# A change to a kernel

A Trainium2 kernel in raw Bass. Each change is traced through the code before it is run; then its result is given, and at the end why.

## The inputs

From the reference program:

~~~python
D_MODEL = 1024
BATCH = 1
SEQ = 256
DEPTH = 2
HEAD_DIM = 64
ROPE_THETA = 500000.0
ROPE_DIM = HEAD_DIM // 4
NORM_EPS = 1e-6
Q_BLOCK = 128
NEG = -1e30
D_FF = 4 * D_MODEL
A_HEADS = 4
A_NOPE = HEAD_DIM - ROPE_DIM
A_VDIM = HEAD_DIM
A_KV_RANK = 128
IDX_HEADS = 4
IDX_DIM = 32
IDX_ROPE = IDX_DIM // 4
DSA_TOPK = 256
B_WIDTH = 256
S5_GROUP = 16
S5_GROUPS = B_WIDTH // S5_GROUP
S5_STATE = 64
S5_DT_MIN = 1e-3
S5_DT_MAX = 1e-1
C_HEADS = 8
C_KV_HEADS = 2
C_GROUP = C_HEADS // C_KV_HEADS
CMP_BLOCK = 32
CMP_STRIDE = 16
SEL_BLOCK = 64
SEL_TOPN = 16
SEL_FORCE = 1e9
WINDOW = 512
D_MIX = A_HEADS * A_VDIM + B_WIDTH + C_HEADS * HEAD_DIM
IN_SIZES = (
    A_HEADS * HEAD_DIM,
    A_KV_RANK,
    ROPE_DIM,
    IDX_HEADS * IDX_DIM,
    IDX_DIM,
    IDX_HEADS,
    B_WIDTH,
    C_HEADS * HEAD_DIM,
    6 * C_KV_HEADS * HEAD_DIM,
    3 * C_HEADS,
)
N_IN = sum(IN_SIZES)
kernel_name = "hybrid_dsa_s5_nsa_parallel_heads"
~~~

The reference program's inputs, by name, type and shape:

~~~text
x: float32 [1, 256, 1024]
positions: int32 [1, 256]
ln1_g: float32 [2, 1024]
w_in: float32 [2, 1024, 2124]
kv_norm_g: float32 [2, 128]
w_uk: float32 [2, 128, 4, 48]
w_uv: float32 [2, 128, 4, 64]
s5_lambda_re: float32 [2, 16, 64]
s5_lambda_im: float32 [2, 16, 64]
s5_log_step: float32 [2, 16]
s5_b_re: float32 [2, 16, 64, 16]
s5_b_im: float32 [2, 16, 64, 16]
s5_c_re: float32 [2, 16, 16, 64]
s5_c_im: float32 [2, 16, 16, 64]
s5_d: float32 [2, 16, 16]
s5_glu_w: float32 [2, 256, 256]
s5_glu_b: float32 [2, 256]
cmp_pos_k: float32 [2, 32, 64]
cmp_pos_v: float32 [2, 32, 64]
cmp_k_w1: float32 [2, 2048, 64]
cmp_k_w2: float32 [2, 64, 64]
cmp_v_w1: float32 [2, 2048, 64]
cmp_v_w2: float32 [2, 64, 64]
gain_a: float32 [2, 256]
gain_b: float32 [2, 256]
gain_c: float32 [2, 512]
w_out: float32 [2, 1024, 1024]
ln2_g: float32 [2, 1024]
w_up: float32 [2, 1024, 4096]
w_down: float32 [2, 4096, 1024]
final_g: float32 [1024]
~~~

## The kernel

This version passes the check below. Parts that the changes do not touch are left out, as marked.

~~~python
from contextlib import ExitStack
import numpy as np
import concourse.bass as bass
from concourse import mybir
F32 = mybir.dt.float32
F32R = mybir.dt.float32r
I32 = mybir.dt.int32
ALU = mybir.AluOpType
ACT = mybir.ActivationFunctionType
AX = mybir.AxisListType
PART = 128
D_MODEL = 1024
SEQ = 256
DEPTH = 2
TT = SEQ // PART
KB = D_MODEL // PART
D_FF = 4 * D_MODEL
EPS = 1e-6
NEG = -1e30
HD = 64
# ... lines 21 to 28 left out
PAIRS = S5_G // 2
# ... lines 30 to 50 left out
RING = 4
PIECE = 1024
TILES = [(O_CQ - 512, 512), (0, O_CQ - 512), (O_CQ, 512), (O_KC, 512), (O_KC + 512, N_IN - O_KC - 512)]
P_IN = 4 * len(TILES)
P_OUT = 8
CHUNK = 512
CHUNKS = D_FF // CHUNK
PIECES = P_IN + P_OUT + 8 * CHUNKS
# ... lines 59 to 77 left out
    def __init__(self, sem, per, seed=0):
        self.sem, self.per, self.seed, self.made = sem, per, seed, 0
    def by(self, ins, n=1):
        ins.then_inc(self.sem, n)
        self.made += n
        return ins
    def at(self, layer, k):
        return layer * self.per + (self.seed + k)
class Steps:
    def __init__(self, eng, sem):
        self.eng, self.sem, self.n = eng, sem, 0
    def __call__(self, ins, wait=True):
# ... lines 90 to 95 left out
def trunk(nc, x_in, positions, ln1_g, w_in, kv_norm_g, w_uk, w_uv, s5_lambda_re, s5_lambda_im,
# ... lines 97 to 100 left out
    with ctx:
        def sb(name, shape, dt=F32):
            return ctx.enter_context(nc.sbuf_tensor(name, shape, dt))
        def sig(name, per, seed=0):
            return Signal(ctx.enter_context(nc.semaphore(name)), per, seed)
        with ExitStack() as split:
            h_hi, h_lo, z_hi, z_lo = (split.enter_context(nc.sbuf_tensor(name, shape, F32R)) for name, shape in (
                ("h_hi", [PART, KB, SEQ]), ("h_lo", [PART, KB, SEQ]),
                ("z_hi", [PART, 2, 4, SEQ]), ("z_lo", [PART, 2, 4, SEQ])))
# ... lines 110 to 124 left out
        x = sb("x", [PART, TT, D_MODEL])
        raw = sb("raw", [PART, RING, PIECE])
        w_hi = sb("w_hi", [PART, RING, PIECE], F32R)
        w_lo = sb("w_lo", [PART, RING, PIECE], F32R)
        proj = sb("proj", [PART, TT, N_IN])
        projf = proj[:].rearrange("p t n -> p (t n)")
        z_relu = projf[:, 0:4 * SEQ]
        z_sq = projf[:, 4 * SEQ:8 * SEQ]
        o_sq = projf[:, 0:KB * SEQ].rearrange("p (k t) -> p k t", k=KB)
# ... lines 134 to 143 left out
        half_neg = sb("half_neg", [PART, 8])
# ... lines 145 to 154 left out
        vcol = sb("vcol", [PART, DEPTH, 85])
# ... lines 156 to 159 left out
        vrow_a = proj[0:40, 1, 0:DEPTH * PART].rearrange("p (l n) -> p l n", l=DEPTH)
        vrow_b = proj[0:45, 1, DEPTH * PART:2 * DEPTH * PART].rearrange("p (l n) -> p l n", l=DEPTH)
        step_rows = proj[32:40, 1, 2 * DEPTH * PART:2 * DEPTH * PART + 2 * DEPTH].rearrange("p (l g) -> p l g", l=DEPTH)
# ... lines 163 to 168 left out
        sp = sb("sp", [PART, 24, PAIRS])
# ... lines 170 to 176 left out
        ct = sb("ct", [PART, DEPTH, 2, PAIRS, 16])
        tab_zone = sb("tab_zone", [PART, 8 * SEQ])
        cqr = tab_zone[:, 0:TT * C_HEADS * HD].rearrange("p (t n) -> p t n", t=TT)
        kvc = tab_zone[:, 5 * SEQ:8 * SEQ].rearrange("p (v g n) -> p v g n", v=2, g=C_KV + 1)
        bp = tab_zone[:].rearrange("p (j i s h) -> p j i s h", j=PAIRS, i=2, s=CQ)
# ... lines 182 to 186 left out
        r1 = sb("r1", [PART, TT])
        r2 = sb("r2", [PART, TT])
# ... lines 189 to 204 left out
        cpos = sb("cpos", [PART, 1])
        gvr = sb("gvr", [PART, C_HEADS, 16])
        kbd = sb("kbd", [PART, C_KV, 16])
        w2d = sb("w2d", [PART, PART])
        pc, pc2 = (cprob[:, i, :].rearrange("p (t h n) -> p t h n", t=TT, h=C_HEADS)
                   for i in range(2))
# ... lines 211 to 216 stand in the diff
        gate = sb("gate", [PART, TT, 3 * C_HEADS])
        isc = dtmp[:, 3, 0:384]
        top8 = sb("top8", [PART, 16])
        abias = isc
        ex = tab_zone[:, 0:4 * 384].rearrange("p (b n) -> p b n", b=4)
        sc = sc_zone[:].rearrange("p (b n) -> p b n", b=4)
# ... lines 223 to 230 left out
        rk_hbm = [nc.dram_tensor(f"rk_hbm{i}", (16, S5_G, PART), F32).ap() for i in range(DEPTH)]
        pb = [ctx.enter_context(nc.psum_tensor(f"pb{i}", [PART, 512], F32)) for i in range(8)]
# ... lines 233 to 240 left out
        raw_in = [sig(f"raw_in{i}", landed(PIECES - RING + i)) for i in range(RING)]
        hi_made = sig("hi_made", PIECES)
        lo_made = sig("lo_made", PIECES, RING)
        used = sig("used", PIECES, RING)
        x_new = sig("x_new", 16, 3)
# ... lines 246 to 253 left out
        craw_in = [sig(f"craw_in{i}", 0) for i in range(DEPTH)]
# ... lines 255 to 259 left out
        fg_in = sig("fg_in", 0)
# ... lines 261 to 265 left out
        uc_in = [sig(f"uc_in{i}", 0) for i in range(DEPTH)]
# ... lines 267 to 276 left out
        rk_out = [sig(f"rk_out{i}", 0) for i in range(DEPTH)]
        tk_in = [sig(f"tk_in{i}", 0) for i in range(DEPTH)]
# ... lines 279 to 337 left out
        c_open = sig("c_open", 4)
        relu_sb = sig("relu_sb", CHUNKS)
        zsq_sb = sig("zsq_sb", CHUNKS)
        zhi_sb = sig("zhi_sb", CHUNKS)
        zlo_sb = sig("zlo_sb", CHUNKS)
        down_ps = sig("down_ps", 1)
# ... lines 344 to 350 stand in the diff
        p_steps = ctx.enter_context(nc.semaphore("p_steps"))
        pairs = [("C", br, b) for br in range(2) for b in range(4)] + [("A", 0, b) for b in range(2)]
        C_PAIRS = C_HEADS
        HI_OUT = (1, 3, 5, 6)
        def load_b(eng, lyr, s):
            for i, bsrc in enumerate((s5_b_re, s5_b_im)):
                eng.dma_start(braw[:, i], bsrc[lyr].rearrange("(j g) p h -> (g p) j h", g=2)).then_inc(s.sem, 16)
        def load_c(eng, lyr):
            for i, csrc in enumerate((s5_c_re, s5_c_im)):
# ... lines 360 to 377 left out
        def load_params(eng, lyr, s, parts=("rows", "k", "v")):
            loads = []
            def ld(dst, src):
                loads.append(eng.dma_start(dst, src).then_inc(s.sem, 16))
# ... lines 382 to 384 left out
                ld(glw[:], s5_glu_w[lyr].rearrange("(k p) n -> p k n", p=PART))
            for i, (a, b) in enumerate(((cmp_k_w1, cmp_k_w2), (cmp_v_w1, cmp_v_w2))):
                if "kv"[i] in parts:
                    ld(w1[:, i], a[lyr].rearrange("(q p) e -> p q e", p=PART))
                    for d in range(2 - i):
                        ld((w2d if i == 0 else w2)[HD * i:HD * i + HD, HD * d:HD * d + HD], b[lyr])
# ... lines 391 to 396 stand in the diff
        def xT_rows(k, stage):
            bank = (0, 1, 2, 3)[k // 2] if stage == 0 else (4, 7, 5, 6)[k // 2]
            return pb[bank][:, (k % 2) * SEQ:(k % 2 + 1) * SEQ]
        def out_rows(k):
            src = {0: pb[4], 1: yg, 2: pb[5], 3: pb[6]}[k // 2]
            return src[:, (k % 2) * SEQ:(k % 2 + 1) * SEQ]
# ... lines 403 to 406 left out
        def _(sp):
            sp.dma_start(pos_i[:], positions.rearrange("o (t p) -> p (o t)", p=PART)).then_inc(pos_loaded.sem, 16)
            sp.dma_start(step_rows, s5_log_step.rearrange("l (j g) -> j l g", g=2)).then_inc(step_row.sem, 16)
            sp.dma_start(vrow_a[0:8], ln1_g.rearrange("l (k p) -> k l p", p=PART)).then_inc(rows_a.sem, 16)
            sp.dma_start(vrow_a[8:16], s5_lambda_re.rearrange("l (j g) p -> j l (g p)", g=2)).then_inc(rows_a.sem, 16)
            sp.dma_start(vrow_a[16:24], s5_lambda_im.rearrange("l (j g) p -> j l (g p)", g=2)).then_inc(rows_a.sem, 16)
            sp.dma_start(vrow_a[24:32], ln2_g.rearrange("l (k p) -> k l p", p=PART)).then_inc(rows_a.sem, 16)
            def first_pieces(lyr, before):
                c0, w = TILES[0]
                for q in range(RING):
                    before(q)
                    raw_in[q].by(sp.dma_start(raw[:, q, 0:2 * w].rearrange("p (k n) -> p k n", k=2),
# ... lines 419 to 421 left out
            for g in range(C_KV):
                sp.dma_start(vrow_b[4:8, :, HD * g:HD * g + HD],
                             gain_c.rearrange("l (g j d) -> g j l d", g=C_KV, d=HD)[g]).then_inc(rows_b.sem, 16)
            for r, src in ((0, gain_a), (2, gain_b), (8, kv_norm_g), (9, s5_glu_b)):
                n = src.shape[1] // PART
                sp.dma_start(vrow_b[r:r + n], src.rearrange("l (k p) -> k l p", p=PART)).then_inc(rows_b.sem, 16)
            sp.dma_start(vrow_b[11:13], s5_d.rearrange("l (k g) h -> k l (g h)", k=2)).then_inc(rows_b.sem, 16)
            for r, src in ((13, cmp_pos_k), (29, cmp_pos_v)):
                sp.dma_start(vrow_b[r:r + 16], src.rearrange("l (q r) d -> q l (r d)", r=2)).then_inc(rows_b.sem, 16)
            load_c(sp, 0)
            load_params(sp, 0, params0, ("rows",))
            for L in range(DEPTH):
                def piece(n, dst, src):
                    sp.wait_ge(lo_made.sem, lo_made.at(L, n + 1 - RING))
                    raw_in[n % RING].by(sp.dma_start(dst, src), 16)
# ... lines 437 to 444 left out
                wo_c = w_out[L, D_MODEL - C_HEADS * HD:D_MODEL].rearrange("(g j d) n -> d g j n", g=C_KV, d=HD)
                for half, _, qs, _ in OUT:
                    for q in qs:
                        dst = raw[:, n % RING, :].rearrange("p (k n) -> p k n", k=2)
                        if q < 2:
                            piece(n, dst, wo_l[:, 2 * q:2 * q + 2, half * 512:half * 512 + 512])
                        else:
                            for g in range(C_KV):
                                piece(n, dst[HD * g:HD * g + HD], wo_c[:, g, 2 * q - 4:2 * q - 2, half * 512:half * 512 + 512])
                        n += 1
                        if L == 0 and n == 22:
                            lags_out(sp, L)
                        if L == 0 and n == 24:
                            lags_in(sp, L)
                        if n == 24:
                            sp.wait_ge(y_g.sem, y_g.at(L, 1))
                            for g in range(4):
                                sp.dma_start(ytok[:, :, 64 * g:64 * g + 64],
# ... lines 463 to 474 left out
                for c in range(1, CHUNKS):
                    up(c)
                    down(c - 1)
                    if L == DEPTH - 1 and c == 1:
                        sp.dma_start(fg, final_g.rearrange("(o d) -> o d", o=1).to_broadcast([PART, D_MODEL])).then_inc(fg_in.sem, 16)
# ... lines 480 to 488 stand in the diff
            step = Steps(pool, p_steps)
            step(pool.memset(ident[:], 0.0))
            def select(t, pattern, op, fill, base, mul):
                step(pool.affine_select(out=t, in_=t, compare_op=op, fill=fill, base=base,
                                        pattern=pattern, channel_multiplier=mul))
# ... lines 494 to 500 left out
            def tt(o, a, b, op, wait=True):
                step(pool.tensor_tensor(o, a, b, op), wait)
            def ts(o, a, s1, s2, op0, op1=ALU.bypass):
                pool.nop(nofuse=True)
                step(pool.tensor_scalar(o, a, s1, s2, op0, op1) if s2 is not None
                     else pool.tensor_scalar(o, a, s1, None, op0))
# ... lines 507 to 516 left out
            def prep(occ):
                lr, li = lam[0][:, occ], lam[1][:, occ]
                S = lambda i: sp[:, i, :]
# ... lines 520 to 522 left out
                ts(S(3), S(2), 1.0 / PI2, MAGIC, ALU.mult, ALU.add)
                ts(S(3), S(3), -MAGIC, None, ALU.add)
                for c in (C1, C2, C3):
                    ts(S(4), S(3), c, None, ALU.mult)
                    tt(S(2), S(2), S(4), ALU.subtract)
                ts(S(2), S(2), 3.1415925, -3.1415925, ALU.min, ALU.max)
                ts(S(4), S(2), PI2 / 4, PI2, ALU.is_gt, ALU.mult)
                ts(S(3), S(2), PI2 / 4, None, ALU.add)
# ... lines 531 to 534 left out
            def prep_rest(occ):
                lr, li = lam[0][:, occ], lam[1][:, occ]
                S = lambda i: sp[:, i, :]
# ... lines 538 to 540 left out
                ts(S(11), S(11), -1.0, None, ALU.add)
# ... lines 542 to 563 left out
            def prep_powers(occ):
                S = lambda i: sp[:, i, :]
# ... lines 566 to 572 left out
                for n in (1, 2, 4):
# ... lines 574 to 576 left out
                    if occ == 0 and n == 2:
                        rstd(0, 1, r1[:], stat[:, 0:2], D_MODEL)
# ... lines 579 to 614 left out
            def rstd(L, k, o, ss, n, scale=1.0):
                pool.wait_ge(sq_sum.sem, sq_sum.at(L, k))
                w = o.shape[1]
                mean = pst[:, 4 * (k - 1):4 * (k - 1) + w]
                ts(mean, ss, scale / n, EPS, ALU.mult, ALU.add)
                r_made.by(pool.tensor_tensor(o, mean, half_neg[:, 0:w], ALU.pow))
# ... lines 621 to 639 left out
            for L in range(DEPTH):
# ... lines 641 to 652 left out
                def lo_out(n):
                    pool.wait_ge(lo_made.sem, lo_made.at(L, n))
                    pool.wait_ge(hi_made.sem, hi_made.at(L, n + 1))
                    lo_made.by(pool.tensor_tensor(w_lo[:, n % RING, :], raw[:, n % RING, :],
                                                  w_hi[:, n % RING, :].bitcast(F32), ALU.subtract))
                for p in range(UNITS):
# ... lines 659 to 661 left out
                    for m in range(2):
                        i = 2 * (p % 2) + m
                        for t, (a, b) in enumerate(((0, PART), (PART, 384))):
# ... lines 665 to 681 left out
                step(add_squares(slice(4, 6), slice(6, 8)))
# ... lines 683 to 687 left out
                rstd(L, 5, r2[:], stat[:, 10:12], D_MODEL)
                if L < DEPTH - 1:
# ... lines 690 to 693 left out
                    prep(L + 1)
                    prep_powers(L + 1)
                    prep_rest(L + 1)
                    prep_near(L + 1)
                    prep_outputs(L + 1)
                    pool.wait_ge(prep_r.sem, prep_r.at(L + 1, 1))
# ... lines 700 to 711 stand in the diff
            def s5_exp(occ):
                step_s5.by(act.activation(sp[:, 0, :], lam[2][:, occ], ACT.Exp))
                act.wait_ge(lrs_s5.sem, lrs_s5.at(occ, 1))
                mag_s5.by(act.activation(sp[:, 1, :], sp[:, 21, :], ACT.Exp))
            def s5_trig(occ):
                act.wait_ge(den_s5.sem, den_s5.at(occ, 1))
                step(act.activation(sp[:, 8, :], sp[:, 2, :], ACT.Sin))
                trig_s5.by(act.activation(sp[:, 9, :], sp[:, 3, :], ACT.Sin))
            def h_parts(L, stage, gains, ks=range(KB)):
                for k in ks:
                    act.wait_ge(xT_ps.sem, xT_ps.at(L, (4 if stage == 2 else 0) + k // 2 + 1))
                    h_hi_made.by(act.activation(h_hi[:, k, :], xT_rows(k, stage),
                                                ACT.Copy, scale=gains[:, k:k + 1]))
            def hi(L, n):
                act.wait_ge(raw_in[n % RING].sem, raw_in[n % RING].at(L, landed(n)))
                act.wait_ge(used.sem, used.at(L, n + 1 - RING))
                hi_made.by(act.activation(w_hi[:, n % RING, 0:width(n)], raw[:, n % RING, 0:width(n)], ACT.Copy))
            def sums(L, c, s):
                for t in range(TT):
                    m = act.activation(projf[:, 0:D_MODEL], x[:, t, :], ACT.Square, accum_out=stat[:, c + t:c + t + 1])
# ... lines 732 to 734 left out
            for b in range(4):
                cols = slice(b * SEQ, (b + 1) * SEQ)
# ... lines 737 to 740 left out
            step(act.activation(sp[:, 23, :], half_neg[:], ACT.Exp))
            def vectors(i, src, a, b):
                act.wait_ge(vec_ps.sem, i)
                vec_sb.by(act.activation(vcol[:, :, a:b], src[:, 0:DEPTH * (b - a)].rearrange("p (l n) -> p l n", l=DEPTH),
                                         ACT.Copy))
            vectors(1, pb[6], 0, 40)
            act.wait_ge(vec_sb.sem, 1)
            for L in range(DEPTH):
                if L == 0:
                    step_s5.by(act.activation(sp[:, 0, :], lam[2][:, 0], ACT.Exp))
                for n in range(4):
# ... lines 752 to 754 left out
                    if L == 0 and n == 0:
                        act.wait_ge(lrs_s5.sem, lrs_s5.at(0, 1))
                        mag_s5.by(act.activation(sp[:, 1, :], sp[:, 21, :], ACT.Exp))
                    if L:
                        h_parts(L, 0, g1[:, L], (2 * n, 2 * n + 1))
                def c_table(lyr, bank):
                    act.wait_ge(ct_ps.sem, ct_ps.at(lyr, 1))
                    for g in range(2):
                        for i in range(2):
                            m = act.activation(
                                ct[64 * g:64 * g + 64, lyr, i].rearrange("p (a j) h -> p a j h", a=2),
                                pb[bank][64 * g:64 * g + 64, i * SEQ:(i + 1) * SEQ]
                                .rearrange("p (a j g h) -> p g a j h", a=2, j=4, g=2)[:, g], ACT.Copy, scale=1.0 - 2 * i)
# ... lines 768 to 783 left out
                if L == 0:
                    step(act.activation(sp[:, 23, :], half_neg[:], ACT.Tanh))
                def tile_out(i):
                    c0, w = TILES[i]
                    act.wait_ge(used.sem, used.at(L, 4 * i + 4))
                    for t in range(TT):
                        src = pb[4 + 2 * (i % 2) + t][:, 0:w]
                        dst = proj[:, t, c0:c0 + w]
                        if c0 == O_CQ:
                            src = src.rearrange("p (g j d) -> p g j d", g=2, d=HD)
                            dst = dst.rearrange("p (j g d) -> p g j d", g=2, d=HD)
                        m = act.activation(dst, src, ACT.Copy, scale=r1[:, t:t + 1])
# ... lines 796 to 808 left out
                step(act.activation(iqT, pb[3][:, 0:SEQ], ACT.Copy), False)
                ix_sb.by(act.activation(ikT, pb[3][:, SEQ:2 * SEQ], ACT.Copy))
                tile_out(1)
                act.wait_ge(tile_sb.sem, tile_sb.at(L, 2))
                for t in range(TT):
                    m = act.activation(cn[:, t, :], proj[:, t, O_CKV:O_CKV + A_RANK], ACT.Square,
                                       accum_out=stat[:, 2 + t:3 + t])
# ... lines 816 to 820 left out
                for h in range(I_HEADS):
                    act.wait_ge(is_ps.sem, is_ps.at(L, h + 1))
                    rel_sb.by(act.activation(rel[:, h, :], pb[h][:, 0:384], ACT.Relu, scale=I_DIM ** -0.5))
                act.wait_ge(uc_in[L].sem, 16 * 8)
                uc_sb.by(act.activation(up_.rearrange("p l (s h) -> p l s h", s=CQ),
                                        uc.rearrange("p s (l h) -> p l s h", l=4), ACT.Copy))
# ... lines 827 to 909 left out
                gate_in.by(act.activation(gate[:], proj[:, :, O_GT:O_GT + 24], ACT.Tanh, scale=0.5))
                a_values()
                def split(first, count):
                    for k in K_ORDER[first:first + count]:
                        m = act.activation(o_sq[:, k, :], out_rows(k), ACT.Square)
# ... lines 915 to 918 left out
                    for k in K_ORDER[first:first + count]:
                        h_hi_made.by(act.activation(h_hi[:, k, :], out_rows(k), ACT.Copy, scale=gm[:, L, k:k + 1]))
                D = int(L == 0)
                for p in range(UNITS + 2):
                    if p < UNITS:
# ... lines 924 to 926 left out
                        for m in range(2):
                            i = 2 * (p % 2) + m
                            for t, (a, b) in enumerate(((0, PART), (PART, 384))):
                                w = act.activation(ex[:, i, a:b], sc[:, i, a:b], ACT.Exp, scale=-1.0,
                                                   bias=nmx[:, i, t:t + 1], accum_out=sm[:, i, t:t + 1])
# ... lines 932 to 934 left out
                    if p >= 2:
# ... lines 936 to 941 left out
                        for m in range(2):
                            w = act.activation(pT[:, 2 * (v % 2) + m, :], pb[2 + m][:, 0:384], ACT.Copy)
# ... lines 944 to 948 left out
                    if p == 1:
# ... lines 950 to 953 left out
                        tanh_c.by(act.activation(gt[:, 2, :], gt[:, 1, :], ACT.Tanh, scale=GELU_A))
                    if p == 2:
                        cq_turned(1)
                    if p == 4 and L < DEPTH - 1:
# ... lines 958 to 960 left out
                    if p == 2:
                        act.wait_ge(y_ps.sem, y_ps.at(L, 1))
                        y_sq.by(act.activation(yt, pb[7][:], ACT.Square, scale=0.044715 ** 0.5))
                    if p == 3:
                        act.wait_ge(y_in.sem, y_in.at(L, 1))
                        y_th.by(act.activation(y2, y2, ACT.Tanh, scale=GELU_A))
# ... lines 967 to 969 left out
                    if p == 7 + D:
                        act.wait_ge(pcT_ps.sem, pcT_ps.at(L, 1))
                        pcT_sb.by(act.activation(pcT[:], pb[4][:, 0:SEQ], ACT.Copy))
                    if p == 6:
                        act.wait_ge(yk_ps.sem, yk_ps.at(L, 1))
                        yk_sb.by(act.activation(yg, pb[7][:], ACT.Copy))
                        yk_half.by(act.activation(yt, pb[7][:], ACT.Copy, scale=0.25))
                    if p == 8:
                        act.wait_ge(glu_ps.sem, glu_ps.at(L, 1))
                        for k in range(2):
                            m = act.activation(pb[7][:, k * SEQ:(k + 1) * SEQ], pb[7][:, k * SEQ:(k + 1) * SEQ],
                                               ACT.Tanh, scale=0.25, bias=glb[:, L, k:k + 1])
# ... lines 982 to 994 left out
                for n in range(24, P_UP0 + 4):
                    if n in (25, 27):
# ... lines 997 to 999 left out
                        sq_sum.by(act.activation(stat[:, a:b], pb[7][:, a:b], ACT.Copy))
# ... lines 1001 to 1003 left out
                def relu(c):
                    par = c % 2
                    act.wait_ge(used.sem, used.at(L, up_at(c) + 4))
# ... lines 1007 to 1012 left out
                    zhi_sb.by(act.activation(z_hi[:, par].rearrange("p f t -> p (f t)"), z_sq, ACT.Copy))
# ... lines 1014 to 1020 left out
                for c in range(2, CHUNKS):
                    if L < DEPTH - 1 and c == 2:
                        s5_exp(L + 1)
                    if L < DEPTH - 1 and c == 3:
                        s5_trig(L + 1)
                        step(act.activation(sp[:, 23, :], half_neg[:], ACT.Tanh))
                    for n in range(up_at(c), up_at(c) + 8):
                        hi(L, n)
# ... lines 1029 to 1042 stand in the diff
            def tt(o, a, b, op, wait=True):
                step(dve.tensor_tensor(o, a, b, op), wait)
            def ts(o, a, s1, s2, op0, op1=ALU.bypass, wait=True):
                step(dve.tensor_scalar(o, a, s1, s2, op0, op1) if s2 is not None
                     else dve.tensor_scalar(o, a, s1, None, op0), wait)
            def stt(o, a, s, b, op0, op1):
                return dve.scalar_tensor_tensor(out=o, in0=a, scalar=s, in1=b, op0=op0, op1=op1)
            dve.memset(nmx[:], 0.0).then_inc(lo_made.sem, RING)
            for t, v in ((half_neg, -0.5), (cmask, 0.0), (mask8, 1.0), (mhalf, 1.0), (mquart, 1.0),
# ... lines 1052 to 1057 left out
            step_put.by(dve.tensor_copy(vrow_a[32:40].rearrange("p l (g n) -> p l g n", g=2),
                                        step_rows.unsqueeze(3).to_broadcast([8, DEPTH, 2, HD])))
# ... lines 1060 to 1065 left out
            ts(ang3[:], ang[:], 1.0 / PI2, MAGIC, ALU.mult, ALU.add)
            ts(ang3[:], ang3[:], -MAGIC, None, ALU.add)
            for c in (C1, C2, C3):
                ts(ang2[:], ang3[:], c, None, ALU.mult)
                tt(ang[:], ang[:], ang2[:], ALU.subtract)
            ts(ang[:], ang[:], 3.1415925, -3.1415925, ALU.min, ALU.max)
            ts(ang2[:], ang[:], PI2 / 4, PI2, ALU.is_gt, ALU.mult)
            ts(ang3[:], ang[:], PI2 / 4, None, ALU.add)
# ... lines 1074 to 1076 left out
            def turn():
# ... lines 1078 to 1085 left out
                for cos_t, sin_t, a, n in ((rc, rs, 0, HALF), (ric, ris, HALF, I_HALF)):
                    for d in range(2):
                        step(dve.tensor_copy(cos_t[:, :, d * n:(d + 1) * n], ang[:, :, a:a + n]))
                    ts(sin_t[:, :, 0:n], ang2[:, :, a:a + n], -1.0, None, ALU.mult)
                    step(dve.tensor_copy(sin_t[:, :, n:2 * n], ang2[:, :, a:a + n]))
            def den(occ):
                dve.wait_ge(den_s5.sem, den_s5.at(occ, 1))
                rden_s5.by(dve.reciprocal(sp[:, 10, :], sp[:, 7, :]))
# ... lines 1094 to 1104 left out
            for L in range(DEPTH):
                def lo(n):
                    dve.wait_ge(hi_made.sem, hi_made.at(L, n + 1))
                    lo_made.by(dve.tensor_tensor(w_lo[:, n % RING, 0:width(n)], raw[:, n % RING, 0:width(n)],
                                                 w_hi[:, n % RING, 0:width(n)].bitcast(F32), ALU.subtract))
                def h_rest(base, gains, src_of, order=range(KB), first=0, count=KB):
                    for i in range(first, first + count):
                        k = order[i]
                        dve.wait_ge(h_hi_made.sem, h_hi_made.at(L, base + (i | 1) + 1))
                        h_lo_made.by(stt(h_lo[:, k, :], src_of(k), gains[:, k:k + 1],
# ... lines 1115 to 1125 left out
                if L == 0:
# ... lines 1127 to 1129 left out
                    dve.memset(cf[:], 0.0).then_inc(x_new.sem, 3)
# ... lines 1131 to 1134 left out
                ts(glb[:, L], glb[:, L], 0.5, None, ALU.mult)
# ... lines 1136 to 1237 left out
                def index_sum():
                    for h in range(I_HEADS):
                        dve.wait_ge(rel_sb.sem, rel_sb.at(L, h + 1))
                        for t, (a, b) in enumerate(((0, PART), (PART, 384))):
                            if h == 0:
                                ts(isc[:, a:b], rel[:, 0, a:b], cs[:, 3, 4 * t:4 * t + 1], None, ALU.mult, wait=t == 1)
# ... lines 1244 to 1270 left out
                def c_open1():
# ... lines 1272 to 1275 left out
                    ts(x1, c1, cpos[:], None, ALU.add, wait=False)
# ... lines 1277 to 1347 left out
                for p in range(UNITS + 2):
                    if p < UNITS:
# ... lines 1350 to 1356 left out
                        for m in range(2):
                            i = 2 * (p % 2) + m
                            for t, (a, b) in enumerate(((0, PART), (PART, 384))):
# ... lines 1360 to 1365 left out
                    if 1 <= p <= UNITS:
                        v = p - 1
                        kind, br, b = pairs[v]
                        both = slice(2 * (v % 2), 2 * (v % 2) + 2)
# ... lines 1370 to 1385 left out
                for s, (half, g, _, banks) in enumerate(OUT):
                    dve.wait_ge(used.sem, used.at(L, OUT_DONE[s]))
                    if g == 0:
                        dve.wait_ge(r_made.sem, r_made.at(L, 4))
                    if half in last:
                        dve.wait_ge(x_new.sem, x_new.at(L, 2 * last[half] + 2))
                    for t in range(TT):
                        dst = x[:, t, half * 512:(half + 1) * 512]
                        x_new.by(stt(dst, pb[banks[t]][:], rg[:, 2 * g + t:2 * g + t + 1], dst,
# ... lines 1395 to 1399 left out
                def square(c):
# ... lines 1401 to 1406 left out
                    zlo_sb.by(dve.tensor_tensor(z_lo[:, par].rearrange("p f t -> p (f t)"), z_sq,
                                                z_hi[:, par].rearrange("p f t -> p (f t)").bitcast(F32), ALU.subtract))
# ... lines 1409 to 1414 left out
                for c in range(2, CHUNKS):
                    if L < DEPTH - 1 and c == 3:
# ... lines 1417 to 1420 left out
                for n in range(down_at(CHUNKS - 1), PIECES):
                    lo(n)
                dve.wait_ge(r_made.sem, r_made.at(L, 5))
                tt(r2[:], r2[:], r2[:], ALU.mult)
                if L < DEPTH - 1:
                    for half in range(2):
                        if half == 0:
                            dve.wait_ge(down_ps.sem, down_ps.at(L, 1))
                        else:
                            dve.wait_ge(used.sem, used.at(L, PIECES))
# ... lines 1431 to 1454 stand in the diff
            pe.wait_ge(ident_made.sem, 1)
            def mm(o, l, r, start, stop):
                return pe.matmul(o, l, r, start=start, stop=stop, skip_group_check=True)
            def mm3(o, lh, ll, rh, rl, start, stop):
                mm(o, lh, rh, start, False)
                mm(o, ll, rh, False, False)
                return mm(o, lh, rl, False, stop)
            def first_vectors():
                pe.wait_ge(rows_a.sem, 16 * 4)
                pe.wait_ge(step_put.sem, 1)
                for lyr in range(DEPTH):
                    m = pe.transpose(pb[6][:, lyr * 40:lyr * 40 + 40], vrow_a[:, lyr, :], ident[0:40, 0:40])
                vec_ps.by(m)
            for L in range(DEPTH):
                def ready(n):
                    pe.wait_ge(lo_made.sem, lo_made.at(L, n + 1))
                def transpose_x(k_new, stage):
                    for b in range(4):
                        if L == 0 and stage == 0:
                            pe.wait_ge(x_loaded[b].sem, 16)
                        elif b % 2 == 0:
                            pe.wait_ge(x_new.sem, x_new.at(L, k_new - 2 + b))
# ... lines 1477 to 1484 left out
                def tile(i, after={}):
# ... lines 1486 to 1488 left out
                    for q in range(4):
                        n = 4 * i + q
                        ready(n)
                        if i == 0:
                            pe.wait_ge(h_lo_made.sem, h_lo_made.at(L, 2 * q + 2))
                        for kk in range(2):
                            k = 2 * q + kk
                            for t in range(TT):
                                o = pb[4 + 2 * (i % 2) + t][:, 0:w]
                                tok = slice(t * PART, (t + 1) * PART)
                                m = mm3(o, h_hi[:, k, tok], h_lo[:, k, tok], w_hi[:, n % RING, kk * w:(kk + 1) * w],
                                        w_lo[:, n % RING, kk * w:(kk + 1) * w],
                                        k == 0, k == KB - 1)
                        used.by(m)
# ... lines 1503 to 1512 left out
                if L == 0:
                    pe.wait_ge(rows_b.sem, 16 * 9)
                    for lyr in range(DEPTH):
# ... lines 1516 to 1556 left out
                def turned(bank, a, srcs):
                    for src in srcs:
                        for t in range(TT):
                            m = pe.transpose(bank[:, a:a + PART], src[:, t], ident[:])
# ... lines 1561 to 1722 left out
                def out_piece(n, half, q, banks, start, stop):
                    ready(n)
                    for kk in range(2):
                        k = 2 * q + kk
                        for t in range(TT):
                            tok = slice(t * PART, (t + 1) * PART)
# ... lines 1729 to 1733 left out
                def out_first():
                    half, _, qs, banks = OUT[0]
# ... lines 1736 to 1744 left out
                for p in range(UNITS + 4):
                    if p < UNITS:
# ... lines 1747 to 1758 left out
                        for t, (a, n) in enumerate(((0, PART), (PART, SEQ))):
                            for m in range(2):
                                d = slice(HD * m, HD * m + HD)
# ... lines 1762 to 1776 left out
                    if p >= 4:
# ... lines 1778 to 1782 left out
                        if v == 2:
                            pe.wait_ge(cq_sb.sem, cq_sb.at(L, 2))
                            if L < DEPTH - 1:
# ... lines 1786 to 1809 left out
                for s, (half, g, qs, banks) in enumerate(OUT[1:], 1):
                    if s >= 3:
                        pe.wait_ge(x_new.sem, x_new.at(L, 2 * (s - 2)))
# ... lines 1813 to 1824 left out
                def up(c):
                    if c >= 2:
                        pe.wait_ge(relu_sb.sem, relu_sb.at(L, c - 1))
                    for q in range(4):
                        ready(up_at(c) + q)
                        if c == 0:
                            pe.wait_ge(h_lo_made.sem, h_lo_made.at(L, 16 + 2 * q + 2))
                        for kk in range(2):
                            k = 2 * q + kk
                            for f in range(4):
                                col = slice(kk * 512 + f * PART, kk * 512 + (f + 1) * PART)
                                m = mm3(pb[2 * (c % 2) + f // 2][:, (f % 2) * SEQ:(f % 2 + 1) * SEQ],
                                        w_hi[:, q, col], w_lo[:, q, col], h_hi[:, k, :], h_lo[:, k, :],
                                        k == 0 and f % 2 == 0, k == KB - 1)
                        used.by(m)
                def down_mm(c, f, t, half, stop):
                    tok = slice(t * PART, (t + 1) * PART)
                    return mm3(pb[4 + 2 * t + half][:], z_hi[:, c % 2, f, tok], z_lo[:, c % 2, f, tok],
                               w_hi[:, f, half * 512:(half + 1) * 512], w_lo[:, f, half * 512:(half + 1) * 512],
                               c == 0 and f == 0, stop)
                def down(c):
                    pe.wait_ge(zlo_sb.sem, zlo_sb.at(L, c + 1))
                    for f in range(4):
                        ready(down_at(c) + f)
                        for t in range(TT):
                            for half in range(2):
                                m = down_mm(c, f, t, half, False)
                        used.by(m)
                up(0)
                for c in range(1, CHUNKS):
                    up(c)
# ... lines 1856 to 1868 stand in the diff
                        if half == 0:
                            ready(PIECES - 4 + f)
                        for t in range(TT):
                            m = down_mm(CHUNKS - 1, f, t, half, f == 3)
                        if half == 1:
                            used.by(m)
                    if half == 0:
                        down_ps.by(m)
                if L < DEPTH - 1:
# ... lines 1878 to 1882 left out
def kernel(**inputs):
# ... lines 1884 to 1891 left out
    out = nc.dram_tensor("out", (1, SEQ, D_MODEL), F32, kind="ExternalOutput").ap()
# ... lines 1893 to 1895 left out
~~~

## The check

Each version is built for the chip and then run in the instruction-level simulator with its race detector on. The run must end, and the outputs must be finite and agree with the reference within bounds. A version can fail by a data race, a semaphore race, a deadlock, NaN or inf, wrong values, a read of memory that it has not written, or a refusal by the build. The simulator fills memory that was never written with NaN and refuses most reads of bytes that still belong to an earlier tile.

## Change 1, to the kernel above

~~~diff
--- before.py
+++ after.py
@@ -211,6 +211,7 @@
         cs = sb("cs", [PART, 4, TT * C_HEADS])
         pcT = cprob[:, 2, :]
         fg = tab_zone[:, 0:D_MODEL]
+        last_x = tab_zone[:, D_MODEL:2 * D_MODEL]
         tail = sb("tail", [PART, 8])
         sc_zone = sb("sc_zone", [PART, 4 * 384])
         rel = ptmp[:].rearrange("p b n -> p (b n)").rearrange("p (h n) -> p h n", h=4)
@@ -344,7 +345,7 @@
         tail_ps = sig("tail_ps", 0)
         tail_sq = sig("tail_sq", 0)
         tail_r = sig("tail_r", 0)
-        fin_x = sig("fin_x", 0)
+        last_g, fin_x = sig("last_g", 0), sig("fin_x", 0)
         stored = sig("stored", 0)
         v_steps = ctx.enter_context(nc.semaphore("v_steps"))
         a_steps = ctx.enter_context(nc.semaphore("a_steps"))
@@ -391,6 +392,7 @@
         OUT = [(0, 1, (1,), (0, 1)), (0, 2, (2, 3), (2, 3)), (1, 1, (1,), (5, 6)),
                (1, 2, (2, 3), (0, 1)), (0, 0, (0,), (2, 3)), (1, 0, (0,), (5, 6))]
         OUT_DONE = [P_IN + sum(len(qs) for _, _, qs, _ in OUT[:s + 1]) for s in range(len(OUT))]
+        LAST = [(0, 0, 512, 4), (0, 512, 512, 5), (1, 0, 512, 6), (1, 512, 256, 0), (1, 768, 256, 1)]
         K_ORDER = (2, 3, 4, 5, 6, 7, 0, 1)
         def s5_loaded(occ):
             return (first.sem if occ else first0.sem), 16 * N_B
@@ -480,9 +482,10 @@
                 down(CHUNKS - 1)
                 if L < DEPTH - 1:
                     first_pieces(L + 1, lambda q: sp.wait_ge(lo_made.sem, lo_made.at(L, PIECES + q + 1 - RING)))
-            for t in range(TT):
-                sp.wait_ge(fin_x.sem, 2 * t + 1)
-                sp.dma_start(out[0, t * PART:(t + 1) * PART, 0:512], x[:, t, 0:512]).then_inc(stored.sem, 16)
+            sp.wait_ge(fin_x.sem, 1)
+            sp.dma_start(out[0, 0:PART, 0:512], x[:, 0, 0:512]).then_inc(stored.sem, 16)
+            sp.wait_ge(fin_x.sem, 3)
+            sp.dma_start(out[0, PART:2 * PART, 0:512], x[:, 1, 0:512]).then_inc(stored.sem, 16)
             sp.wait_ge(stored.sem, 16 * 2 * TT)
         @block.gpsimd
         def _(pool):
@@ -700,12 +703,16 @@
                     prep_far(L + 1)
                 if L < DEPTH - 1:
                     rstd(L + 1, 1, r1[:], stat[:, 0:2], D_MODEL)
-            for t in range(TT):
-                pool.wait_ge(tail_sq.sem, 2 * t + 2)
-                mean = tail[:, 4 + t:5 + t]
-                tt(mean, tail[:, 2 * t:2 * t + 1], tail[:, 2 * t + 1:2 * t + 2], ALU.add)
-                ts(mean, mean, 1.0 / D_MODEL, EPS, ALU.mult, ALU.add)
-                pool.tensor_tensor(r1[:, t:t + 1], mean, half_neg[:, 0:1], ALU.pow).then_inc(tail_r.sem, 1)
+            pool.wait_ge(tail_sq.sem, 2)
+            tt(tail[:, 5:6], tail[:, 0:1], tail[:, 1:2], ALU.add)
+            ts(tail[:, 5:6], tail[:, 5:6], EPS, None, ALU.add)
+            pool.tensor_tensor(r1[:, 0:1], tail[:, 5:6], half_neg[:, 0:1], ALU.pow).then_inc(tail_r.sem, 1)
+            pool.wait_ge(tail_sq.sem, 4)
+            tt(tail[:, 6:7], tail[:, 2:3], tail[:, 3:4], ALU.add)
+            ts(tail[:, 6:7], tail[:, 6:7], EPS, None, ALU.add)
+            pool.wait_ge(tail_sq.sem, 5)
+            tt(tail[:, 7:8], tail[:, 4:5], tail[:, 6:7], ALU.add)
+            pool.tensor_tensor(r1[:, 1:2], tail[:, 7:8], half_neg[:, 0:1], ALU.pow).then_inc(tail_r.sem, 1)
         @block.scalar
         def _(act):
             step = Steps(act, a_steps)
@@ -1029,14 +1036,17 @@
                     relu(c)
                 for n in range(down_at(CHUNKS - 1), PIECES):
                     hi(L, n)
-            for t in range(TT):
-                for half in range(2):
-                    act.wait_ge(x_new.sem, x_new.at(DEPTH - 1, 12 + 2 * t + half + 1))
-                    act.activation(projf[:, (2 * t + half) * 512:(2 * t + half + 1) * 512], x[:, t, half * 512:(half + 1) * 512], ACT.Square,
-                                   accum_out=tail[:, 2 * t + half:2 * t + half + 1]).then_inc(tail_sq.sem, 1)
-            for t in range(TT):
-                act.wait_ge(fin_x.sem, 2 * t + 2)
-                act.dma_start(out[0, t * PART:(t + 1) * PART, 512:1024], x[:, t, 512:1024]).then_inc(stored.sem, 16)
+            for i, (t, c, w, _) in enumerate(LAST):
+                act.wait_ge(x_new.sem, x_new.at(DEPTH - 1, 13 + i + 1))
+                act.activation(projf[:, t * D_MODEL + c:t * D_MODEL + c + w], x[:, t, c:c + w], ACT.Square,
+                               scale=1.0 / 32, accum_out=tail[:, i:i + 1]).then_inc(tail_sq.sem, 1)
+                if i == 2:
+                    act.wait_ge(fin_x.sem, 2)
+                    act.dma_start(out[0, 0:PART, 512:1024], x[:, 0, 512:1024]).then_inc(stored.sem, 16)
+            act.wait_ge(last_g.sem, 3)
+            act.wait_ge(tail_r.sem, 2)
+            step(act.activation(x[:, 1, 512:1024], last_x[:, 512:1024], ACT.Copy, scale=r1[:, 1:2]))
+            act.dma_start(out[0, PART:2 * PART, 512:1024], x[:, 1, 512:1024]).then_inc(stored.sem, 16)
         @block.vector
         def _(dve):
             step = Steps(dve, v_steps)
@@ -1431,24 +1441,25 @@
                         for t in range(TT):
                             dst = x[:, t, half * 512:(half + 1) * 512]
                             x_new.by(stt(dst, pb[4 + 2 * t + half][:], r2[:, t:t + 1], dst, ALU.mult, ALU.add))
-            def scaled(t):
-                dve.wait_ge(tail_r.sem, t + 1)
-                if t == 0:
-                    dve.wait_ge(fg_in.sem, 16)
-                for half in range(2):
-                    dst = x[:, t, half * 512:(half + 1) * 512]
-                    stt(dst, dst, r1[:, t:t + 1], fg[:, half * 512:(half + 1) * 512], ALU.mult, ALU.mult)\
-                        .then_inc(fin_x.sem, 1)
-            for t in range(TT):
-                for half in range(2):
-                    dve.wait_ge(tail_ps.sem, 2 * t + half + 1)
-                    dst = x[:, t, half * 512:(half + 1) * 512]
-                    x_new.by(stt(dst, pb[4 + 2 * t + half][:], r2[:, t:t + 1], dst, ALU.mult, ALU.add))
-                    if (t, half) == (1, 0):
-                        dve.wait_ge(x_new.sem, x_new.at(DEPTH - 1, 14))
-                        scaled(0)
-            dve.wait_ge(x_new.sem, x_new.at(DEPTH, 0))
-            scaled(1)
+            dve.wait_ge(fg_in.sem, 16)
+            dve.wait_ge(used.sem, used.at(DEPTH - 1, PIECES - 4))
+            x_new.by(stt(x[:, 1, 512:1024], pb[7][:], r2[:, 1:2], x[:, 1, 512:1024], ALU.mult, ALU.add))
+            dve.wait_ge(x_new.sem, x_new.at(DEPTH - 1, 13))
+            for i, (t, c, w, bank) in enumerate(LAST):
+                dve.wait_ge(tail_ps.sem, i + 1)
+                dst = x[:, t, c:c + w]
+                x_new.by(stt(dst, pb[bank][:, 0:w], r2[:, t:t + 1], dst, ALU.mult, ALU.add))
+                if t:
+                    dve.wait_ge(x_new.sem, x_new.at(DEPTH - 1, 13 + i + 1))
+                    last_g.by(dve.tensor_tensor(last_x[:, c:c + w], dst, fg[:, c:c + w], ALU.mult))
+                if i == 2:
+                    dve.wait_ge(tail_r.sem, 1)
+                    for half in range(2):
+                        d = x[:, 0, half * 512:(half + 1) * 512]
+                        stt(d, d, r1[:, 0:1], fg[:, half * 512:(half + 1) * 512], ALU.mult, ALU.mult).then_inc(fin_x.sem, 1)
+            dve.wait_ge(last_g.sem, 3)
+            dve.wait_ge(tail_r.sem, 2)
+            dve.tensor_scalar(x[:, 1, 0:512], last_x[:, 0:512], r1[:, 1:2], None, ALU.mult).then_inc(fin_x.sem, 1)
         @block.tensor
         def _(pe):
             pe.nop().then_inc(used.sem, RING)
@@ -1856,13 +1867,15 @@
                     down(c - 1)
                 pe.wait_ge(zlo_sb.sem, zlo_sb.at(L, CHUNKS))
                 if L == DEPTH - 1:
-                    for t in range(TT):
-                        for half in range(2):
-                            for f in range(4):
-                                if (t, half) == (0, 0):
-                                    ready(PIECES - 4 + f)
-                                m = down_mm(CHUNKS - 1, f, t, half, f == 3)
-                            tail_ps.by(m)
+                    for t, c, w, bank in LAST:
+                        tok = slice(t * PART, (t + 1) * PART)
+                        for f in range(4):
+                            if (t, c) == (0, 0):
+                                ready(PIECES - 4 + f)
+                            m = mm3(pb[bank][:, 0:w],
+                                    z_hi[:, (CHUNKS - 1) % 2, f, tok], z_lo[:, (CHUNKS - 1) % 2, f, tok],
+                                    w_hi[:, f, c:c + w], w_lo[:, f, c:c + w], bank < 4 and f == 0, f == 3)
+                        tail_ps.by(m)
                     break
                 for half in range(2):
                     for f in range(4):
~~~

### Trace

1. Hunks in order.
- `last_x = tab_zone[:, D_MODEL:2 * D_MODEL]`: a new view beside `fg`.
- A new semaphore `last_g`.
- `LAST`: five (t, c, w, bank) entries on banks 4, 5, 6, 0, 1.
- SP stores: waits on `fin_x` 1 and 3.
- Pool tail: columns 0..4 become sums, 5..7 temporaries; waits `tail_sq` 2, 4, 5.
- ACT tail: five squares, a store in the middle, a final scaled copy and a store.
- DVE tail: bank 7 added early, five adds, three products into `last_x`, two scalings of row block 0, one final scaling.
- PE tail: five groups replace four.

2. `tab_zone` bounds. Its shape is `[PART, 8 * SEQ]` = 2048 columns. `fg` takes 0..1023 and `last_x` 1024..2047, so they are disjoint and in bounds. Do older users still touch the upper half? `kvc` (1280..2047) and `ex` (0..1535) belong to attention. DVE writes `last_x` only after `tail_ps` 3, which PE raises after `down(6)` and the first three groups of `LAST` in layer 1. `bp` serves the S5 preparation; its lines are left out, and the printed `L + 1` work is guarded by `L < DEPTH - 1`. No printed late user remains.

3. PE groups. `PIECES` = 20 + 8 + 64 = 92, divisible by 4, so piece `PIECES - 4 + f` sits in slot f, as `w_hi[:, f, c:c + w]` assumes. All four `ready` calls happen in the first group; later groups reuse the slots, and nothing reloads them in the last layer. Banks 4, 5, 6 continue their sums with start false. Banks 0 and 1 get start on `bank < 4 and f == 0`, in the first of the three matmuls only, since `mm3` passes false afterwards. The Trainium skill's PSUM page says a first matmul clears the bank's bits and overwrites; only one group is opened in each of banks 0 and 1, so no open sum is lost. Widths are 256 and 512 fp32, within one bank.

4. Are banks 0 and 1 free? `up(c)` uses `2 * (c % 2) + f // 2`: chunk 6 uses 0 and 1, chunk 7 uses 2 and 3. `down(6)` waits `zlo_sb.at(L, 7)`, which comes after the relu and square of chunk 6. The tail additionally waits `zlo_sb.at(L, CHUNKS)`. The interior of `relu` is partly left out, but z_lo of chunk 6 needs its relu output, hence the reads of those banks.

5. Bank 7. It holds t = 1, columns 512..1023 for chunks 0..6; chunk 7's part goes to banks 0 and 1. DVE waits `used.at(DEPTH - 1, PIECES - 4)` = 92 + 4 + 88 = 184. The pieces counted are 20 + 8 + 32 up + 28 down = 88, with `down(6)` last. The final increment rides on its last matmul, which is the t = 1, half = 1 one, and matmuls complete in program order. PE writes bank 7 no more, so there is no collision. The group never gets a stop flag; on the hardware that flag has no effect and a synchronised read of a partial sum is allowed. The sum over chunks is complete: b7·r2 + b0·r2 for 512..767, and b7·r2 + b1·r2 for 768..1023.

6. Can that early add deadlock or read r2 too soon? It follows `lo(n)` up to piece 91. Piece 91 needs `used` at 88 in `hi`, which `down(6)` gives without any tail instruction. `tt(r2[:], ...)` passes through `step`, whose body is left out; the removed loop read r2 after the same call. Earlier readers of x for stat 10..11 finished before `r_made` 5, waited above.

7. `x_new` counts. Layer 1 base is 16 + 3 = 19. OUT gives 6 × 2 = 12, bank 7 makes 13, and the loop gives 14..18. DVE waits 13 before the loop, which orders the second update of x[:, 1, 512:]. ACT waits 13 + i + 1: i = 0 needs 14, i = 2 needs 16, i = 4 needs 18. Each matches its add. No printed wait on a later-layer value remains, and all increments come from DVE in order.

8. Removed waits: DVE's `x_new.at(14)` before `scaled(0)` and `x_new.at(DEPTH, 0)` before `scaled(1)`. The first is replaced by the wait for 16 at i = 2, since t is 1 there. The second is replaced by `last_g` 3, each product having waited for its own add.

9. Row block 0. DVE at i = 2 waits `tail_r` 1; Pool raises it after `tail_sq` 2, meaning squares 0 and 1 have read x[:, 0]. The in-place scaling therefore cannot overtake those reads. ACT, after square 2, waits `fin_x` 2, needing only squares 0 and 1. DVE then proceeds to i = 3 and ACT to square 3. No cycle forms.

10. Row block 1. `last_g` rises at i = 2, 3, 4, hence 3. Pool waits `tail_sq` 4, forms tail6 = tail2 + tail3 + EPS, waits 5, then tail7 = tail4 + tail6, and raises `tail_r` to 2. After both waits, DVE writes x[:, 1, 0:512] and ACT writes x[:, 1, 512:1024]: disjoint halves. Readers of those bytes were squares 2..4 (covered by `tail_sq` 5) and the products (covered by `last_g` 3). Does same-engine WAR on ACT need more? `tail_r` 2 covers it. The DMA on ACT follows `step`, whose default is `wait=True`.

11. Arithmetic. Square with scale 1/32 yields x²/1024, so the sums are means and adding `EPS` alone is right. `last_x` is x·g, scaled by r afterwards: the same product. Five sum columns and temporaries 5..7 fill `tail` [PART, 8] without overlap.

12. Scratch. Squares write projf 0..2047, over `z_relu` and `z_sq`. The last readers are the z_hi and z_lo of chunk 7, which precede `zlo_sb` 8, then `tail_ps`, then `x_new` 14. Different squares use disjoint ranges.

13. Stores. `fin_x` is raised 1 and 2 by the scalings and 3 by the last DVE op. SP waits 1 and 3, ACT 2. Four DMAs of 16 give 64 = `16 * 2 * TT`. The `fg_in` wait moved earlier; its load is issued at c == 1, so it blocks nothing.

14. Operand rules. Every DVE add has one PSUM input, Pool touches SBUF only, and the ACT copy takes a [P, 1] scale as `tile_out` does. DVE reads bank 4 while PE is on 5, and so on down the list; the banks are distinct.

15. Weighing. The riskiest new access is the early read of bank 7, closed by `dve.wait_ge(used.sem, used.at(DEPTH - 1, PIECES - 4))`. Next is the reuse of banks 0 and 1, closed by the `zlo_sb` waits. No fault was found in the printed lines; the version is expected to pass, with small residual risk in left-out users of `tail` or `tab_zone`.

Verdict before the run: it passes the check (chance of passing: 90 in 100).

### Result

The version passed the check.

## Why change 1 passed

A near version failed with a data race:

~~~text
PsumBankConflict: PSUM bank conflict (core 0): DVE READ(pb7) and the earlier PE WRITE(pb7) both use PSUM bank 7, partitions 0-31, and nothing orders them: the earlier instruction is PE instruction #3796 and engine DVE is only synchronized with PE instructions through #3784.
Prior Instruction I-8010 :  PE Matmult out=[dt.float32@pb7_set+256:[[512, 128], [1, 256]]] in=[dt.float32r@w_lo_set+3840:[[4096, 128], [1, 256]], dt.float32r@z_hi_set+1920:[[2048, 128], [1, 128]]] start_tensor_calc=False stop_tensor_calc=True tile_size=(128, 128) tile_position=(0, 0)  update:S[tail_ps]++1
[cut]
~~~

From that version to this one (the hunks that bear on the fault; 5 others are left out):

~~~diff
--- before.py
+++ after.py
@@ -394,5 +393,5 @@
                (1, 2, (2, 3), (0, 1)), (0, 0, (0,), (2, 3)), (1, 0, (0,), (5, 6))]
         OUT_DONE = [P_IN + sum(len(qs) for _, _, qs, _ in OUT[:s + 1]) for s in range(len(OUT))]
-        LAST = [(0, 0, 512), (0, 512, 512), (1, 0, 512), (1, 512, 256), (1, 768, 256)]
+        LAST = [(0, 0, 512, 4), (0, 512, 512, 5), (1, 0, 512, 6), (1, 512, 256, 0), (1, 768, 256, 1)]
         K_ORDER = (2, 3, 4, 5, 6, 7, 0, 1)
         def s5_loaded(occ):
@@ -1440,11 +1443,14 @@
                             x_new.by(stt(dst, pb[4 + 2 * t + half][:], r2[:, t:t + 1], dst, ALU.mult, ALU.add))
             dve.wait_ge(fg_in.sem, 16)
-            for i, (t, c, w) in enumerate(LAST):
+            dve.wait_ge(used.sem, used.at(DEPTH - 1, PIECES - 4))
+            x_new.by(stt(x[:, 1, 512:1024], pb[7][:], r2[:, 1:2], x[:, 1, 512:1024], ALU.mult, ALU.add))
+            dve.wait_ge(x_new.sem, x_new.at(DEPTH - 1, 13))
+            for i, (t, c, w, bank) in enumerate(LAST):
                 dve.wait_ge(tail_ps.sem, i + 1)
                 dst = x[:, t, c:c + w]
-                x_new.by(stt(dst, pb[4 + 2 * t + c // 512][:, c % 512:c % 512 + w], r2[:, t:t + 1], dst, ALU.mult, ALU.add))
+                x_new.by(stt(dst, pb[bank][:, 0:w], r2[:, t:t + 1], dst, ALU.mult, ALU.add))
                 if t:
-                    dve.wait_ge(x_new.sem, x_new.at(DEPTH - 1, 12 + i + 1))
-                    tt(last_x[:, c:c + w], dst, fg[:, c:c + w], ALU.mult, i == 4)
+                    dve.wait_ge(x_new.sem, x_new.at(DEPTH - 1, 13 + i + 1))
+                    last_g.by(dve.tensor_tensor(last_x[:, c:c + w], dst, fg[:, c:c + w], ALU.mult))
                 if i == 2:
                     dve.wait_ge(tail_r.sem, 1)
@@ -1864,12 +1868,12 @@
                 pe.wait_ge(zlo_sb.sem, zlo_sb.at(L, CHUNKS))
                 if L == DEPTH - 1:
-                    for t, c, w in LAST:
+                    for t, c, w, bank in LAST:
                         tok = slice(t * PART, (t + 1) * PART)
                         for f in range(4):
                             if (t, c) == (0, 0):
                                 ready(PIECES - 4 + f)
-                            m = mm3(pb[4 + 2 * t + c // 512][:, c % 512:c % 512 + w],
+                            m = mm3(pb[bank][:, 0:w],
                                     z_hi[:, (CHUNKS - 1) % 2, f, tok], z_lo[:, (CHUNKS - 1) % 2, f, tok],
-                                    w_hi[:, f, c:c + w], w_lo[:, f, c:c + w], False, f == 3)
+                                    w_hi[:, f, c:c + w], w_lo[:, f, c:c + w], bank < 4 and f == 0, f == 3)
                         tail_ps.by(m)
                     break
~~~

The easiest place to break is the split of the last quarter, token block 1 columns 512..1023, into two 256-wide pieces so that DVE can add one while PE computes the other.

In the near version both pieces used `pb[4 + 2 * t + c // 512]`, which is bank 7 for (1, 512) and (1, 768). DVE waited only `tail_ps` 4 before adding the first piece. PE was then free to write the second piece's columns, `pb7_set+256`. The message names that pair: a DVE read of bank 7 against PE #3796, with DVE synchronized only through #3784. The gap is 12 matmuls, exactly one piece of four `f` trips of `mm3`, and #3796 carries the next `tail_ps` increment. The columns are disjoint, but the PSUM page's rule is bank × quadrant, so the two accesses can also collide on a chip when they overlap in time.

`LAST` now sends these pieces to banks 0 and 1, opened by `bank < 4 and f == 0`. While DVE reads bank 0, PE writes bank 1. The sum of chunks 0 to 6 in bank 7 is added beforehand, after `dve.wait_ge(used.sem, used.at(DEPTH - 1, PIECES - 4))`. That value is 184, reached on the last matmul of `down(6)`, after which PE never writes bank 7. Both parts scale by `r2[:, 1:2]`, so the total is the same apart from rounding.

The trace in hindsight. The forecast was right. Steps 3, 5 and 14 decided it: fresh groups in banks 0 and 1, bank 7 read only after `used` reaches 92 + 4 + 88 = 184, and DVE and PE on different banks for every entry of `LAST`. Steps 2, 4 and 6 leaned on left-out lines: late users of `tab_zone`, the interior of `relu`, and the body of `step`. The pass, with the race detector on, settles those doubts for the simulator only; no chip run is shown.

To carry over. When one matmul output is split by columns so that VectorE drains the first part while TensorE computes the second, check that the two parts lie in different PSUM banks, since disjoint columns of one bank × quadrant still collide. If the parts move to new banks, check that the old bank's partial sum is added once, after its last matmul.
